# A change to a kernel

A Trainium2 kernel in raw Bass. Each change is traced through the code before it is run; then its result is given, and at the end why.

## The inputs

From the reference program:

~~~python
D_MODEL = 1024
BATCH = 1
SEQ = 1024
DEPTH = 1
DEC_BATCH = 8
DEC_SEQ = 8
PAST_LEN = 2048
PAGE_SIZE = 128
HEAD_DIM = 64
N_ATT_HEADS = 12
ATT_WIDTH = N_ATT_HEADS * HEAD_DIM
CONV_WIDTH = D_MODEL - ATT_WIDTH
MIX_WIDTH = ATT_WIDTH + CONV_WIDTH
CONV_K = 31
DILATED_BRANCHES = ((128, 1), (512, 4), (2048, 16))
MAX_WINDOW = 2048
N_BUCKETS = 32
MAX_EXACT = N_BUCKETS // 2
MAX_DISTANCE = 2048
N_MEM = 256
X_HEADS = 4
X_HEAD_DIM = D_MODEL // X_HEADS
D_FF = -(-(8 * D_MODEL) // (3 * 256)) * 256
EPS = 1e-6
ATT_SCALE = HEAD_DIM ** -0.5
X_SCALE = X_HEAD_DIM ** -0.5
kernel_name = 'hybrid_dilated_conformer_decoder_step'
_drawn_inputs = setup_inputs
def setup_inputs(seed: int = 0) -> dict:
    key = jax.random.key(seed)
    ks = jax.random.split(key, 32)
    f32 = jnp.float32
    buf_len = min(MAX_WINDOW, PAST_LEN)
    def nrm(k, shape, scale=1.0):
        return jax.random.normal(k, shape, f32) * scale
    def gain(k, shape):
        return 1.0 + 0.05 * jax.random.normal(k, shape, f32)
    return {
        'x_prompt': nrm(ks[0], (BATCH, SEQ, D_MODEL)),
        'x_sample': nrm(ks[1], (DEC_BATCH, DEC_SEQ, D_MODEL)),
        'mem_prompt': nrm(ks[2], (BATCH, N_MEM, D_MODEL)),
        'cache_win_k': nrm(ks[3], (DEPTH, DEC_BATCH, buf_len, N_ATT_HEADS, HEAD_DIM)),
        'cache_win_v': nrm(ks[4], (DEPTH, DEC_BATCH, buf_len, N_ATT_HEADS, HEAD_DIM)),
        'cache_conv': nrm(ks[5], (DEPTH, DEC_BATCH, CONV_K - 1, CONV_WIDTH), 0.5),
        'cache_mem_k': nrm(ks[6], (DEPTH, DEC_BATCH, N_MEM, X_HEADS, X_HEAD_DIM)),
        'cache_mem_v': nrm(ks[7], (DEPTH, DEC_BATCH, N_MEM, X_HEADS, X_HEAD_DIM)),
        'rpb_table': nrm(ks[8], (N_BUCKETS, N_ATT_HEADS), 0.5),
        'norm_mix_g': gain(ks[9], (DEPTH, D_MODEL)),
        'w_in': nrm(ks[10], (DEPTH, D_MODEL, 3 * ATT_WIDTH + 2 * CONV_WIDTH), D_MODEL ** -0.5),
        'conv_w': nrm(ks[11], (DEPTH, CONV_K, CONV_WIDTH), CONV_K ** -0.5),
        'conv_b': nrm(ks[12], (DEPTH, CONV_WIDTH), 0.02),
        'conv_ln_g': gain(ks[13], (DEPTH, CONV_WIDTH)),
        'conv_ln_b': nrm(ks[14], (DEPTH, CONV_WIDTH), 0.02),
        'w_out': nrm(ks[15], (DEPTH, MIX_WIDTH, D_MODEL), MIX_WIDTH ** -0.5),
        'norm_x_g': gain(ks[16], (DEPTH, D_MODEL)),
        'norm_mem_g': gain(ks[17], (DEPTH, D_MODEL)),
        'w_xq': nrm(ks[18], (DEPTH, D_MODEL, X_HEADS * X_HEAD_DIM), D_MODEL ** -0.5),
        'w_xk': nrm(ks[19], (DEPTH, D_MODEL, X_HEADS * X_HEAD_DIM), D_MODEL ** -0.5),
        'w_xv': nrm(ks[20], (DEPTH, D_MODEL, X_HEADS * X_HEAD_DIM), D_MODEL ** -0.5),
        'w_xo': nrm(ks[21], (DEPTH, X_HEADS * X_HEAD_DIM, D_MODEL), (X_HEADS * X_HEAD_DIM) ** -0.5),
        'norm_ffn_g': gain(ks[22], (DEPTH, D_MODEL)),
        'w_ffn_gate': nrm(ks[23], (DEPTH, D_MODEL, D_FF), D_MODEL ** -0.5),
        'w_ffn_up': nrm(ks[24], (DEPTH, D_MODEL, D_FF), D_MODEL ** -0.5),
        'w_ffn_down': nrm(ks[25], (DEPTH, D_FF, D_MODEL), D_FF ** -0.5),
        'norm_final_g': gain(ks[26], (D_MODEL,)),
    }
def setup_inputs(seed=0):
    import zlib
    import numpy as np
    out = dict(_drawn_inputs(seed))
    spreads = {}
    factors = {'conv_b': 4.631, 'conv_ln_g': 2.787, 'conv_ln_b': 8.0, 'norm_x_g': 8.0}
    for name, (base, spread) in spreads.items():
        noise = np.random.default_rng([zlib.crc32(name.encode()), seed]).standard_normal(out[name].shape)
        drawn = base * np.exp(spread * noise) if base else spread * noise
        out[name] = __import__('jax').numpy.asarray(drawn.astype(out[name].dtype))
    for name, factor in factors.items():
        out[name] = (out[name] * factor).astype(out[name].dtype)
    return out
~~~

## The kernel

This version passes the check below. Parts that the changes do not touch are left out, as marked.

~~~python
import math
from contextlib import ExitStack
import numpy as np
import concourse.bass as bass
from concourse import mybir
F32 = mybir.dt.float32
F32R = mybir.dt.float32r
ALU = mybir.AluOpType
ACT = mybir.ActivationFunctionType
AX = mybir.AxisListType
P = 128
D = 1024
# ... lines 13 to 50 left out
def layer_step(nc, A):
    ctx = ExitStack()
    with ctx:
# ... lines 54 to 321 left out
        xq_ready = sem("xq_ready")
        xq_done = sem("xq_done")
        xs_ready = sem("xs_ready")
        xmx_done = sem("xmx_done")
        xe_done = sem("xe_done")
        xn_done = sem("xn_done")
        xt_turned = sem("xt_turned")
        xt_done = sem("xt_done")
        xv_ready = sem("xv_ready")
        xv_hi = sem("xv_hi")
        xv_lo = sem("xv_lo")
        c_in = [sem(f"c_in{i}") for i in range(5)]
        cq_ready = sem("cq_ready")
        xf_full = [sem(f"xf_full{i}") for i in range(2)]
        xf_free = [sem(f"xf_free{i}") for i in range(2)]
        cs_ready = sem("cs_ready")
        c_act = sem("c_act")
        c_dve = sem("c_dve")
        co_hi = sem("co_hi")
        def own_head(h, src):
            return src[:, 0:2 * P].rearrange("p (c b r) -> p c b r", c=2, b=4)[:, :, :, NI * h:NI * h + NI]
        f_ready = sem("f_ready")
        f_tanh = sem("f_tanh")
        f_gate = sem("f_gate")
        f_gated = sem("f_gated")
        f_silu = sem("f_silu")
        f_whole = sem("f_whole")
        f_factor = sem("f_factor")
        f_hi = sem("f_hi")
        f_lo = sem("f_lo")
        d_ready = sem("d_ready")
        d_added = sem("d_added")
        y_scaled = sem("y_scaled")
        y_turned = [sem(f"y_turned{i}") for i in range(2)]
        y_done = [sem(f"y_done{i}") for i in range(2)]
        def proj_products(slot, rhs_hi, rhs_lo, groups, banks, chunks=KC):
            out = []
            for g, (t0, n) in enumerate(groups):
                for kc in range(chunks):
                    for m, (w, r) in enumerate(((w_hi, rhs_hi), (w_hi, rhs_lo), (w_lo, rhs_hi))):
                        out.append((g, banks[g][:, 0:n], w[slot][:, kc * P:(kc + 1) * P],
                                    r[:, kc, t0:t0 + n], kc == 0 and m == 0,
                                    kc == chunks - 1 and m == 2))
            return out
        TURNS = ((0, 3), (3, 6), (6, 9))
        FACTOR_BANKS = (bank[6], bank[7], bank[5])
        GLU = [(n, g) for g in range(3) for n in range(2)] + [(n, g) for n in range(2, 4) for g in range(3)]
        TURN_AFTER = {(0, 0): 3, (0, 2): 4, (1, 1): 5, (1, 2): 6, (2, 1): 7, (2, 2): 8}
        def glu_out(e):
            n, g = GLU[e]
            return (t_done if n % 2 else a_done), 3 * (n // 2) + g + 1
        def glu_count(e):
            return sum(g < 2 for n, g in GLU[:e + 1])
        QKV = range(FIRST_QKV, FIRST_QKV + 3 * PAIRS)
        CONV_TILES = 12
        CONV_UNITS = [(tap, c) for tap in range(TAPS) for c in range(2)]
        SUM_TILE, SQ_TILE = FIRST_QKV + 12, FIRST_QKV + 15
        def conv_units(n, g):
            at = 3 * (n - FIRST_QKV) + g
            if at >= 3 * CONV_TILES:
                return range(0)
            return range(len(CONV_UNITS) * at // (3 * CONV_TILES), len(CONV_UNITS) * (at + 1) // (3 * CONV_TILES))
        def turned_in(n):
            c, which = divmod(n - 1 - FIRST_QKV, 3)
            return (c, which) if n > FIRST_QKV and which < 2 else None
        STEPS, UNITS = 4 * PAIRS, 2 * PAIRS
        def chunks(d):
            a = d % 4
            return [(h, 0, 0, (a + 1) * P, 0, a, h) for h in range(2)] \
                + [(h, 1, (a + 1) * P, 512, 0, 7 - a, 2 + h) for h in range(2)] \
                + [(h, 2, (a + 1) * P + 512, (4 - a) * P, 512, 7 - a, h) for h in range(2)]
        def segment(d, s):
            a = d % 4
            return slice(0, (a + 1) * P) if s == 0 else slice((a + 1) * P, 9 * P)
        FILL = {}
# ... lines 397 to 418 stand in the diff
                for i in range(2, 4):
                    FILL["K1", u, i] = len(FILL)
        number("P", STEPS - 1, 5)
        number("O", STEPS - 1, 1)
        number("PS", UNITS - 1, 3)
        number("OS", UNITS - 1, 1)
        number("OT", UNITS - 1, 1)
        FILLS = [len(range(b, len(FILL), 3)) for b in range(3)]
        KEY_DMAS = (2, 2, 4)
        VALUE_DMAS = 6
        def member(u, g):
            return 2 * (u // 4) + g // 2, 2 * (u % 4) + g % 2
        def member_columns(g):
            return slice(P * (g // 2), P * (g // 2) + P)
        NEW_TILES = ((0, 4), (4, 8), (8, 11))
        XU = XH * QT
        def beside_step(v):
            n, odd = divmod(v, 2)
            parts = []
            if not odd and 1 <= n <= 8:
                parts.append(("S", n - 1, 0))
            if not odd and n in (5, 9):
                parts.append(("C", n // 9, 0))
            if n < 8:
                parts += [("K", n, 2 * odd), ("K", n, 2 * odd + 1)]
            elif 9 <= n < 17:
                parts.append(("W" if odd else "V", n - 9, 0))
            return parts
        XFILL = {}
        for v in range(XU + 2):
            for part in beside_step(v):
                if part[0] != "S":
                    XFILL[part] = len(XFILL)
        def xfill(kind, n, i=0):
            f = XFILL[kind, n, i]
            return bank[5 + f % 2], f % 2, f // 2
        def c_place(kind, n):
            return (n % 4, n // 4 + 1) if kind == "K" else ((4, 0, 1, 2)[n % 4], n // 4 + (3 if n % 4 else 1))
        block = ctx.enter_context(nc.Block())
        @block.sync
        def _(sp_):
            def hold(s, value):
                sp_.wait_ge(s, value)
                sp_.sem_inc(tick, 1)
            def load_w(n, src):
                slot, use = weight_turn(n)
                if n >= 2:
                    sp_.wait_ge(w_ready[slot], use - 1)
                sp_.dma_start(w_raw[slot][:, :].rearrange("p (k c) -> p k c", c=P), src)\
                   .then_inc(w_loaded[slot], 16)
            def w_cols(w, c0):
                return w[:, c0:c0 + P].rearrange("(k p) c -> p k c", p=P)
            x_p, x_s = A["x_prompt"], A["x_sample"]
            def load_x(t):
                if t < QT:
                    sp_.dma_start(x_nat[t], x_p[t * P:(t + 1) * P, :]).then_inc(x_in[t], 16)
                else:
                    sp_.dma_start(x_nat[t][0:TS, :], x_s).then_inc(x_in[t], 16)
            load_x(0)
            sp_.dma_start(g_mix[:, :], A["norm_mix_g"].partition_broadcast(P)).then_inc(gmix_loaded, 16)
            load_x(1)
            load_x(2)
            load_w(0, w_cols(A["w_in"], 3 * AW))
            load_w(1, w_cols(A["w_in"], 3 * AW + CW))
            for t in range(3, QT + 1):
                load_x(t)
            sp_.dma_start(table[:, :], A["rpb_table"].rearrange("b h -> h b"),
                           allow_slow_non_contiguous=True).then_inc(tab_loaded, 16)
            sp_.wait_ge(pool_step, 4)
            sp_.dma_start(vec_nat[0:TAPS, :], A["conv_w"]).then_inc(vec_loaded, 16)
            for r, name in ((32, "conv_b"), (33, "conv_ln_g"), (34, "conv_ln_b")):
                sp_.dma_start(vec_nat[r:r + 1, :], A[name]).then_inc(vec_loaded, 16)
            for r, name in ((0, "norm_x_g"), (8, "norm_ffn_g"), (16, "norm_final_g")):
                sp_.dma_start(gain_nat[r:r + KC, :], A[name]).then_inc(vec_loaded, 16)
            for g in range(2):
# ... lines 494 to 499 left out
            def load_qkv(n):
                c, which = divmod(n - FIRST_QKV, 3)
# ... lines 502 to 532 left out
            for n in range(FIRST_QKV + 3, FIRST_QKV + 3 * PAIRS):
                load_qkv(n)
                c, which = divmod(n - FIRST_QKV - 5, 3)
# ... lines 536 to 553 left out
            def cached(rows, u, b):
                p, e = divmod(u, 4)
# ... lines 556 to 578 left out
            def keys_turned(u, j):
                f = FILL[f"K{j}", u, 1 if j == 2 else 3]
# ... lines 581 to 611 left out
            for u in range(UNITS):
# ... lines 613 to 627 left out
                if u:
                    f = FILL["OS", u - 1, 0]
# ... lines 630 to 635 left out
                elif u == UNITS - 3:
# ... lines 637 to 654 left out
            f = FILL["OS", UNITS - 1, 0]
# ... lines 656 to 666 left out
            def load_c(kind, n):
                e, h = divmod(n, XH)
# ... lines 669 to 694 left out
            for n in range(8):
                if n == 0:
                    sp_.wait_ge(xs_ready, QT)
                elif n < 4:
# ... lines 699 to 746 left out
        def _(pool):
# ... lines 748 to 783 left out
            def spread_sums(d):
                if d:
                    f = FILL["P", d - 1, 4]
# ... lines 787 to 797 left out
            def split_m(i):
# ... lines 799 to 802 left out
                else:
                    f = FILL["OS", UNITS - 1, 0]
# ... lines 805 to 827 left out
        def _(pe):
# ... lines 829 to 892 left out
            for n in QKV:
# ... lines 894 to 896 left out
                for g, out, w, r, start, stop in proj_products(slot, h_hi, h_lo, GROUPS, banks):
# ... lines 898 to 900 left out
                    elif start:
# ... lines 902 to 905 left out
                    elif stop:
                        last.then_inc(w_used[slot], 1)
                    if not stop:
                        continue
                    if n == FIRST_QKV and g == 0:
                        pe.wait_ge(u_done, 6)
                        for c in range(2):
                            pe.transpose(bank[6][0:TS, c * P:(c + 1) * P], u_new[:, c, :], ident[:, :])
                            last = pe.transpose(bank[6][0:HIST, CW + c * P:CW + (c + 1) * P],
                                                u_p[:, c, TP:TP + HIST], ident[:, :])
                        last.then_inc(vec_turned, 1)
                    if turned_in(n):
                        turn_kv(*turned_in(n), g)
                    if n == SUM_TILE and g < 2:
                        if g == 0:
                            pe.wait_ge(kv_done, 2 * (n - FIRST_QKV))
                            pe.wait_ge(ln_step, 1)
                            ln_sum(y_conv, 0)
                            ln_sum(y_conv, 1)
                        else:
                            pe.wait_ge(ln_step, 3)
                            ln_sum(y_conv, 2)
                    if n == SQ_TILE and g < 2:
                        if g == 0:
                            pe.wait_ge(kv_done, 2 * (n - FIRST_QKV))
                            pe.wait_ge(ln_act, 2)
                            ln_sum(ln_sq, 0)
                            ln_sum(ln_sq, 1)
                        else:
                            pe.wait_ge(ln_act, 3)
                            ln_sum(ln_sq, 2)
            def fill(kind, at, i=0):
                f = FILL[kind, at, i]
                if f >= 3:
                    pe.wait_ge(t_free[f % 3], f // 3)
                return bank[4 + f % 3], t_full[f % 3]
            def emptied(kind, at, count):
                for i in range(max(0, count - 3), count):
                    f = FILL[kind, at, i]
                    pe.wait_ge(t_free[f % 3], f // 3 + 1)
            def turn_keys(u, j, fills):
                q = 3 * u + j
                if 0 in fills:
                    pe.wait_ge(kn_in[q % 2], 16 * sum(KEY_DMAS[p % 3] for p in range(q % 2, q + 1, 2)))
                for i in fills:
                    out, full = fill(f"K{j}", u, i)
                    for k in range(4):
                        g, t = (i, k) if j < 2 else (2 * i + k // 2, k % 2)
                        last = pe.transpose(out[:, k * P:(k + 1) * P], kb[q % 2][:, g % 2, t, member_columns(g)],
                                            ident[:, :])
                    last.then_inc(full, 1)
            def sample_scores(u, j):
                emptied(f"K{j}", u, 2 if j == 2 else 4)
                if 3 * u + j:
                    pe.wait_ge(sr_done, 3 * u + j)
                else:
                    pe.wait_ge(kv_done, 36)
                for g in range(4):
                    c, b = member(u, g)
                    keys = kt2[:, g, :] if j == 2 else kt01[:, g, :]
                    last = pe.matmul(bank[7][32 * g:32 * g + 32, 0:256 if j == 2 else 512], q_blk[:, c, b, :], keys,
                                     start=True, stop=True)
                if j == 2:
                    for g in (0, 2):
                        c, b = member(u, g)
                        last = pe.matmul(bank[7][32 * g:32 * g + 64, 256:256 + TS],
                                         q_blk[:, c, b:b + 2, :].rearrange("p b r -> p (b r)"),
                                         k_T[c][:, TP:T], start=True, stop=True)
                last.then_inc(st_ready, 1)
            def scores(d):
                c = d // 4
                for m, (h, _, _, n, key0, qb, at) in enumerate(chunks(d)):
                    if m >= 4:
                        pe.wait_ge(sc_free, 6 * d + m - 3)
                    elif d:
                        pe.wait_ge(sc_free, 6 * (d - 1) + (m + 5 if m < 2 else m + 1))
# ... lines 982 to 989 stand in the diff
                        h, at = divmod(k, 9)
                        last = pe.transpose(out[:, (k - 4 * i) * P:(k - 4 * i + 1) * P], sp[:, h, at * P:(at + 1) * P],
                                            ident[:, :])
                    if i == 4:
                        pe.wait_ge(rr_spread, 4 * d + 4)
                        for s in range(2):
                            last = pe.transpose(out[:, (2 + s) * P:(3 + s) * P], rrec[:, s, :], ident[:, :])
                    last.then_inc(full, 1)
            def values(d):
                c, a = divmod(d, 4)
                emptied("P", d, 5)
                out, full = fill("O", d)
                for s, qb in enumerate((a, 7 - a)):
                    for k in range(qb + 1):
                        for h in range(2):
                            at = 9 * h + (a + 1) * s + k
                            last = pe.matmul(out[HD * h:HD * h + HD, s * P:(s + 1) * P],
                                             v_nat[c][:, k, HD * h:HD * h + HD], p_T[:, at * P:(at + 1) * P],
                                             start=k == 0, stop=k == qb)
                last.then_inc(full, 1)
            def turn_sample_p(u, fills=range(3)):
                pe.wait_ge(sx_done, u + 1)
                for i in fills:
                    t0, t1 = NEW_TILES[i]
                    out, full = fill("PS", u, i)
                    for t in range(t0, t1):
                        n = P if t < KT else TS
                        last = pe.transpose(out[0:n, (t - t0) * P:(t - t0 + 1) * P], srow[:, t * P:t * P + n], ident[:, :])
                    last.then_inc(full, 1)
            def sample_values(u):
                emptied("PS", u, 3)
                last_unit = u == UNITS - 1
                pe.wait_ge(vn_in, 16 * VALUE_DMAS * (u + 1))
                if last_unit:
                    pe.wait_ge(vn_early_in, 16 * 2)
                out, full = fill("OS", u)
                for t in range(KT + 1):
                    for g in range(4):
                        c = member(u, g)[0]
                        place = vn_early if last_unit and t < EARLY else vn
                        keys = place[:, g % 2, t, member_columns(g)] if t < KT else vs_nat[:, c * P:(c + 1) * P]
                        last = pe.matmul(out[32 * g:32 * g + 32, 0:P], pT_s[:, t, 32 * g:32 * g + 32], keys,
                                         start=t == 0, stop=t == KT)
                last.then_inc(full, 1)
            def turn_sample_out(u):
                emptied("OS", u, 1)
                out, full = fill("OT", u)
                pe.transpose(out[:, 0:P], o_sb[:, :], ident[:, :]).then_inc(full, 1)
            pe.wait_ge(qkv_done, 9 * PAIRS)
# ... lines 1039 to 1053 stand in the diff
                    if u:
                        sample_values(u - 1)
                    sample_scores(u, 2)
                else:
                    sample_scores(u, 0)
                    turn_keys(u, 1, [0, 1])
                if d:
                    values(d - 1)
                if not second:
                    turn_keys(u, 1, [2, 3])
                if second and u:
                    turn_sample_out(u - 1)
            turn_p(STEPS - 1)
            values(STEPS - 1)
            turn_sample_p(UNITS - 1)
            sample_values(UNITS - 1)
            def turn_x_again(t):
                rows = P if t < QT else TS
                if t % 3 == 0:
                    pe.wait_ge(x_loaded[t // 3], 48)
                for j in range(2):
                    if t:
                        pe.wait_ge(xr_done[j], t)
                    for k in range(4):
                        last = pe.transpose(bank[6 + j][:, k * P:k * P + rows],
                                            x_again[t][0:rows, (4 * j + k) * P:(4 * j + k + 1) * P],
                                            ident[0:rows, 0:rows])
                    last.then_inc(xr_turned, 1)
            def turn_memory(t):
                pe.wait_ge(m_step, 6 + t)
                for j in range(2):
                    if t:
                        pe.wait_ge(m_lo_done, j + 1)
                    else:
                        pe.wait_ge(xr_done[j], QT + 1)
                    for k in range(4):
                        last = pe.transpose(bank[6 + j][:, k * P:(k + 1) * P],
                                            mn[t][:, (4 * j + k) * P:(4 * j + k + 1) * P], ident[:, :])
                    last.then_inc(m_turned, 1)
            def project_memory(j):
                slot, use = m_place("M", j)
                pe.wait_ge(w_ready[slot], use)
                if j < 2:
                    pe.wait_ge(m_lo_done, 4)
                else:
                    pe.wait_ge(m_kv_done, j - 1)
                if j == 7:
                    pe.wait_ge(n_rms, 2)
                for _, out, w, r, start, stop in proj_products(slot, m_hi, m_lo, ((0, NM),),
                                                               [bank[6 + j % 2]]):
                    last = pe.matmul(out, w, r, start=start, stop=stop)
                last.then_inc(w_used[slot], 1)
            def turn_mem(j):
                pe.wait_ge(m_read, j + 1)
                src = m_v[j // 2 % 2] if j % 2 else mk_T[:, j // 2, :]
                for t in range(2):
                    last = pe.transpose(bank[6 + j % 2][:, t * P:(t + 1) * P],
                                        src[:, t * P:(t + 1) * P], ident[:, :])
                last.then_inc(m_kv_turned, 1)
            def project(kind, j, ready, free, beside_it):
                slot, use = m_place(kind, j)
                pe.wait_ge(w_ready[slot], use)
                for g in range(3):
                    free(g)
                    products = proj_products(slot, g_hi, g_lo, GROUPS[g:g + 1], residual_banks[j % 2][g:g + 1])
                    for third in range(3):
                        for _, out, w, r, start, stop in products[8 * third:8 * third + 8]:
                            last = pe.matmul(out, w, r, start=start, stop=stop)
                        if third == 2:
                            last.then_inc(*((ready, 1) if g < 2 else (w_used[slot], 1)))
                        beside_it(g, third)
            def project_stream(n0, turns, step, rhs, banks, groups, free, ready, free_per, base=0):
                prods = [proj_products(s, *rhs, groups, banks[s]) for s in range(2)]
                ng = len(groups)
                with pe.Fori(0, turns) as i:
# ... lines 1129 to 1159 left out
            def project_out(j):
                def free(g):
                    if j == 0:
                        pe.wait_ge(cv_lo, KC * (g + 1))
                    elif j == 1:
# ... lines 1165 to 1181 left out
            def project_q(j):
                def free(g):
                    if j == 0:
                        pe.wait_ge(n_lo, KC * (g + 1))
                    elif j == 1:
# ... lines 1187 to 1199 left out
            for kind, j in M_TILES:
                if kind == "O":
                    project_out(j)
                elif kind == "M":
# ... lines 1204 to 1262 left out
            for v in range(XU + 3):
                if v < XU:
                    h, qb = divmod(v, QT)
# ... lines 1266 to 1293 left out
                for kind, n, i in beside_step(v):
                    if kind == "K":
                        turn_c_keys(n, i)
                    elif kind == "S":
                        c_scores(n)
                    elif kind == "C":
                        turn_c_p(n)
                    elif kind == "V":
# ... lines 1302 to 1326 left out
            def first_gate_up(n):
                for g in range(3):
                    pe.wait_ge(fn_lo, KC * (g + 1))
                    for k in range(2):
# ... lines 1331 to 1340 left out
                        elif (g, k) == (1, 1):
# ... lines 1342 to 1367 left out
            def turn_y(t, j):
# ... lines 1369 to 1371 left out
                elif j == 1 and t >= 3:
# ... lines 1373 to 1385 left out
                if t + 4 <= QT:
                    turn_y(t + 4, 0)
        @block.scalar
        def _(act):
            act.wait_ge(pool_step, 5)
            act.activation(first_root[:, :], eps[:, :], ACT.Sqrt)
            for t in range(QT + 1):
                rows, at = (P if t < QT else TS), slice(t, t + 1)
                act.wait_ge(x_in[t], 16)
                act.activation(squares_of_x[0:rows, :], x_nat[t][0:rows, :], ACT.Square,
                               accum_out=ssq[0:rows, at]).then_inc(x_rms, 1)
                act.wait_ge(x_rms, 2 * t + 1)
                act.activation(rms[0:rows, at], ssq[0:rows, at], ACT.Sqrt, bias=eps[0:rows, 0:1],
                               scale=1.0 / D).then_inc(x_rms, 1)
                for tt in ([t - 1] if t else []) + ([t] if t == QT else []):
                    n = P if tt < QT else TS
                    for j in range(2):
                        act.wait_ge(x_turned, 2 * tt + j + 1)
                        src = bank[4 + 2 * (tt % 2) + j][:, :].rearrange("p (k n) -> p k n", k=4)[:, :, 0:n]
                        act.activation(h_hi[:, 4 * j:4 * j + 4, tt * P:tt * P + n], src, ACT.Copy)\
                           .then_inc(hi_done, 1)
            for e, (n, g) in enumerate(GLU):
                slot, use = weight_turn(n)
                t0, w = GROUPS[g]
                if g < 2:
                    act.wait_ge(glu_ready, glu_count(e))
                else:
                    act.wait_ge(w_used[slot], use)
                if n >= 2:
                    act.wait_ge(u_done, g + 1)
                if n % 2 == 0:
                    act.activation(a_half[:, t0:t0 + w], bank[e % 4][:, 0:w], ACT.Copy, scale=0.5).then_inc(a_done, 1)
                else:
                    act.activation(tanh_g[:, t0:t0 + w], bank[e % 4][:, 0:w], ACT.Tanh, scale=0.5).then_inc(t_done, 1)
            act.wait_ge(vec_turned, 3)
            act.activation(us_nat[:, :], bank[6][0:TS, 0:CW], ACT.Copy).then_inc(un_done, 1)
            act.activation(up_nat[:, :], bank[6][0:HIST, CW:2 * CW], ACT.Copy).then_inc(un_done, 1)
            def read_kv(c, which, j):
                r = 6 * c + 3 * which + j
                src, (t0, t1) = bank[6 + r % 2], TURNS[j]
                act.wait_ge(kv_turned, r + 1)
                if r == 3:
                    act.wait_ge(s1a_over, 1)
                if not which and c and j == 0:
                    act.wait_ge(k_out, 16 * c)
                dst, new = (v_nat[c], vs_nat) if which else (k_nat, ks_nat)
                full = min(t1, QT)
                last = act.activation(dst[:, t0:full, :], src[:, 0:P * (full - t0)].rearrange("p (t c) -> p t c", c=P),
                                      ACT.Copy)
                if t1 > QT:
                    last = act.activation(new[0:TS, c * P:(c + 1) * P], src[0:TS, P * 2:P * 3], ACT.Copy)
                last.then_inc(kv_done, 1)
            def swish_half(c):
                for g, (t0, n) in enumerate(GROUPS):
                    act.wait_ge(ln_step, 10 + 3 * c + g + 1)
                    act.activation(ln_sq[:, c, t0:t0 + n], y_conv[:, c, t0:t0 + n], ACT.Identity,
                                   bias=half_vec[:, c, 1:2], scale=half_vec[:, c, 0:1]).then_inc(ln_act, 1)
                    act.wait_ge(ln_act, 5 + 2 * (3 * c + g) + 1)
                    act.activation(ln_th[c][:, t0:t0 + n], ln_sq[:, c, t0:t0 + n], ACT.Tanh).then_inc(ln_act, 1)
            for n in QKV:
                if n == SUM_TILE + 1:
                    for c in range(2):
                        act.wait_ge(ln_step, 6 + c)
                        act.activation(ln_sq[:, c, :], y_conv[:, c, :], ACT.Square).then_inc(ln_act, 1)
                if n == SQ_TILE:
                    for g, (t0, w) in enumerate(GROUPS):
                        act.wait_ge(ln_sums, 3 + g + 1)
                        act.activation(ln_sd[:, t0:t0 + w], bank[6 + g % 2][:, 0:w], ACT.Sqrt, bias=eps[:, 0:1],
                                       scale=1.0 / CW).then_inc(ln_act, 1)
                if turned_in(n):
                    for j in range(3):
                        read_kv(*turned_in(n), j)
                        if n == SQ_TILE + 1 and j < 2:
                            swish_half(j)
            def filled(kind, at, i=0):
# ... lines 1461 to 1477 stand in the diff
            def softmax(d):
                for e in range(4):
                    h, s = e % 2, e // 2
                    act.wait_ge(nm_ready, 4 * d + e + 1)
                    act.activation(sp[:, h, segment(d, s)], sp[:, h, segment(d, s)], ACT.Exp, bias=nmax[:, h, s:s + 1],
                                   accum_out=rsum[:, h, s:s + 1]).then_inc(ex_done, 1)
            def sample_softmax(u):
                act.wait_ge(snm_done, 2 * u + 2)
                act.activation(srow[:, :], srow[:, :], ACT.Exp, bias=snm[:, 0:1], accum_out=srs[:, 0:1])\
                   .then_inc(sx_done, 1)
            def turned_sample_p(u):
                for i, (t0, t1) in enumerate(NEW_TILES):
                    src, free = filled("PS", u, i)
                    full = min(t1, KT)
                    last = act.activation(pT_s[:, t0:full, :], src[:, 0:(full - t0) * P]
                                          .rearrange("p (t n) -> p t n", n=P), ACT.Copy)
                    if t1 > KT:
                        last = act.activation(pT_s[0:TS, KT, :], src[0:TS, (KT - t0) * P:(KT - t0 + 1) * P], ACT.Copy)
                    last.then_inc(free, 1)
            for d in range(STEPS):
# ... lines 1498 to 1508 stand in the diff
            sample_softmax(UNITS - 1)
            turned_sample_p(UNITS - 1)
            def attended_hi(g):
                t0, n = GROUPS[g]
                for k in range(KC):
                    act.activation(g_hi[:, k, t0:t0 + n], xT[:, k, t0:t0 + n], ACT.Copy).then_inc(cv_hi, 1)
            act.wait_ge(ln_step, 22)
            act.wait_ge(v_out, 96)
            f = FILL["O", STEPS - 1, 0]
            act.wait_ge(t_free[f % 3], f // 3 + 1)
            attended_hi(0)
            attended_hi(1)
            f = FILL["OT", UNITS - 1, 0]
            act.wait_ge(t_free[f % 3], f // 3 + 1)
            attended_hi(2)
            for t in range(QT + 1):
                n = P if t < QT else TS
                if t in (0, 2, 5):
                    act.wait_ge(cv_lo, KC * (1 + (0, 2, 5).index(t)))
                act.wait_ge(xr_turned, 2 * t + 1)
                act.activation(xT[:, 0:4, t * P:t * P + n],
                               bank[6][:, :].rearrange("p (k n) -> p k n", k=4)[:, :, 0:n],
                               ACT.Copy).then_inc(xr_done[0], 1)
            act.wait_ge(m_in, 48)
            for t in range(2):
                if t:
                    act.wait_ge(m_step, 2 * t)
                act.activation(tools_x["sq"][0][:, 0:D], mn[t], ACT.Square, accum_out=m_ssq[:, t:t + 1]).then_inc(m_step, 1)
                act.wait_ge(m_step, 2 * t + 1)
                act.activation(m_rms[:, t:t + 1], m_ssq[:, t:t + 1], ACT.Sqrt, bias=eps[:, 0:1], scale=1.0 / D)\
                   .then_inc(m_step, 1)
            def square(tools, turn, i, s):
                act.wait_ge(r_added, 6 * i + (30 * turn + 6 + 3 * s + 3))
                act.sem_inc(tick, 1)
                act.activation(tools["sq"][s][:, :], xT[:, 2 * i + s, :], ACT.Square).then_inc(r_squared, 1)
            def squares(tools, turn):
                with act.Fori(0, KC // 2) as i:
                    for s in range(2):
                        square(tools, turn, i, s)
            def root(tools, turn):
                act.wait_ge(n_sum, turn + 1)
                for a, z, n in ((0, QT, P), (QT, QT + 1, TS)):
                    act.activation(tools["rms"][0:n, a:z], bank[7][0:n, a:z], ACT.Sqrt, bias=eps[0:n, 0:1],
                                   scale=1.0 / D).then_inc(n_rms, 1)
            act.wait_ge(m_step, 4)
            def memory_hi(t):
                for j in range(2):
                    act.wait_ge(m_turned, 2 * t + j + 1)
                    act.activation(m_hi[:, 4 * j:4 * j + 4, t * P:(t + 1) * P],
                                   bank[6 + j][:, :].rearrange("p (k n) -> p k n", k=4), ACT.Copy).then_inc(m_hi_done, 1)
            def read_memory(j):
                slot, use = m_place("M", j)
                act.wait_ge(w_used[slot], use)
                src = bank[6 + j % 2][:, 0:NM]
                act.activation(m_v[j // 2 % 2][:, :] if j % 2 else mk_T[:, j // 2, :], src, ACT.Copy)\
                   .then_inc(m_read, 1)
            for kind, j in M_TILES[:M_TILES.index(("O", KC - 1))]:
                if (kind, j) == ("O", 2):
                    memory_hi(0)
                    memory_hi(1)
                if kind == "O":
                    square(tools_x, 0, j // 2, j % 2)
                else:
                    read_memory(j)
            for g, (t0, n) in enumerate(GROUPS):
                if g == 2:
                    for m in turned_beside(("Q", 0)):
                        read_memory(m)
                act.wait_ge(r_added, 3 * KC + 3 + g + 1)
                for k in range(KC):
                    act.activation(g_hi[:, k, t0:t0 + n], xT[:, k, t0:t0 + n], ACT.Copy,
                                   scale=gains[:, k:k + 1]).then_inc(n_hi, 1)
            square(tools_x, 0, KC // 2 - 1, 1)
            root(tools_x, 0)
# ... lines 1583 to 1602 left out
            def c_out_hi(n):
                e, h = divmod(n, XH)
# ... lines 1605 to 1609 left out
            for v in range(XU + 4):
# ... lines 1611 to 1628 left out
                for kind, n, i in beside_step(v):
                    if kind == "K" and i % 2 == 0:
                        read_c_keys(n, i)
                    elif kind == "S" and n % XH == XH - 1:
                        c_exp(n // XH)
                    elif kind == "C":
                        read_c_p(n)
                    elif kind == "W":
# ... lines 1637 to 1697 left out
        def _(dve):
# ... lines 1699 to 1773 left out
            def read_qkv(n, g):
                c, which = divmod(n - FIRST_QKV, 3)
# ... lines 1776 to 1786 left out
                elif which == 0:
# ... lines 1788 to 1790 left out
                elif g < 2:
# ... lines 1792 to 1838 left out
            for n in QKV:
                for g in range(3):
# ... lines 1841 to 1848 left out
                    if n == SUM_TILE:
# ... lines 1850 to 1852 left out
                        elif g == 1:
                            centre(2)
                    if n == SQ_TILE:
# ... lines 1856 to 1858 left out
                        elif g == 2:
# ... lines 1860 to 1863 left out
                    elif n == SQ_TILE + 1:
# ... lines 1865 to 1868 left out
            def filled(kind, at, i=0):
                f = FILL[kind, at, i]
# ... lines 1871 to 1884 left out
            def turned_keys(u, j, fills):
                for i in fills:
                    src, free = filled(f"K{j}", u, i)
                    dve.tensor_copy(kt01[:, i, :], src[:, :]).then_inc(free, 1)
            def bias_scores(d):
                if d % 4 == 0:
                    dve.wait_ge(strip_loaded, 32 * (d // 4 + 1))
                for m, (h, s, at, n, key0, qb, of) in enumerate(chunks(d)):
# ... lines 1893 to 1900 left out
                    elif m >= 4:
# ... lines 1902 to 1934 left out
            def read_values(d):
                c, a = divmod(d, 4)
# ... lines 1937 to 1945 left out
            def read_sample(u):
                p, e = divmod(u, 4)
# ... lines 1948 to 1955 left out
            for d in range(STEPS):
                u, second = divmod(d, 2)
                if not second:
                    turned_keys(u, 0, range(4))
                if u and not second:
                    inverse_sample_sum(u - 1)
                bias_scores(d)
                bias_sample(u, 1 if second else 0)
                if second:
# ... lines 1965 to 1975 left out
                if not second:
                    turned_keys(u, 1, [2, 3])
                if second and u:
# ... lines 1979 to 2137 left out
            def c_out_lo(n):
                e, h = divmod(n, XH)
# ... lines 2140 to 2150 left out
            for v in range(XU + 5):
# ... lines 2152 to 2166 left out
                for kind, n, i in beside_step(v):
                    if kind == "K" and i % 2:
                        read_c_keys(n, i)
                    elif kind == "S" and n % XH == XH - 1:
                        c_max(n // XH)
                    elif kind == "C":
                        c_inverse(n)
                    elif kind == "V":
                        read_c_values(n)
                    elif kind == "W":
# ... lines 2177 to 2207 left out
            def gate(n, i=None):
                base, first_ch = (0, 0) if i is None else (4, 2)
                at = lambda v, per: v if i is None else per * i + v
                for ch in range(2):
                    for k in range(2):
                        slot, use = weight_turn(n + 2 * ch + k, i, 6)
                        for g, (t0, w) in enumerate(GROUPS):
# ... lines 2215 to 2217 left out
                            elif g < 2:
# ... lines 2219 to 2254 left out
            def add_down(n, i=None):
                for r in range(24):
                    k, rr = divmod(r, 12)
# ... lines 2258 to 2264 left out
                    o, g = divmod(r, 3)
# ... lines 2266 to 2333 left out
~~~

## The check

Each version is built for the chip and then run in the instruction-level simulator with its race detector on. The run must end, and the outputs must be finite and agree with the reference within bounds. A version can fail by a data race, a semaphore race, a deadlock, NaN or inf, wrong values, a read of memory that it has not written, or a refusal by the build. The simulator fills memory that was never written with NaN and refuses most reads of bytes that still belong to an earlier tile.

## Change 1, to the kernel above

~~~diff
--- before.py
+++ after.py
@@ -397,22 +397,28 @@
         def number(kind, at, count):
             for i in range(count):
                 FILL[kind, at, i] = len(FILL)
+        def first_fills(d):
+            u, second = divmod(d, 2)
+            if not d:
+                return [("K0", 0, i) for i in range(4)]
+            p = [("P", d - 1, i) for i in range(5)]
+            if second:
+                k = [("K2", u, i) for i in range(2)]
+                return p[0:2] + k[0:1] + p[2:4] + k[1:2] + p[4:5]
+            k = [("K0", u, i) for i in range(4)]
+            s = [("PS", u - 1, i) for i in range(3)]
+            return [p[0], k[0], p[1], k[1], p[2], k[2], p[3], k[3], p[4]] + s
         for d in range(STEPS):
             u, second = divmod(d, 2)
-            if d:
-                number("P", d - 1, 5)
+            for kind, at, i in first_fills(d):
+                FILL[kind, at, i] = len(FILL)
             if second:
-                number("K2", u, 2)
                 if u:
                     number("OS", u - 1, 1)
                 number("O", d - 1, 1)
                 if u:
                     number("OT", u - 1, 1)
             else:
-                for i in range(4):
-                    FILL["K0", u, i] = len(FILL)
-                    if u and i < 3:
-                        FILL["PS", u - 1, i] = len(FILL)
                 number("K1", u, 2)
                 if d:
                     number("O", d - 1, 1)
@@ -982,8 +988,8 @@
                     half = slice(HD * h, HD * h + HD)
                     pe.matmul(bank[at][:, 0:n], q_T[c][half, qb * P:(qb + 1) * P], k_T[c][half, key0:key0 + n],
                               start=True, stop=True).then_inc(sc_ready, 1)
-            def turn_p(d):
-                for i in range(5):
+            def turn_p(d, fills=range(5)):
+                for i in fills:
                     pe.wait_ge(ex_done, 4 * d + (3 if i < 2 else 4))
                     out, full = fill("P", d, i)
                     for k in range(4 * i, min(18, 4 * i + 4)):
@@ -1039,15 +1045,13 @@
             pe.wait_ge(kv_done, 6 * PAIRS)
             for d in range(STEPS):
                 u, second = divmod(d, 2)
-                if d:
-                    turn_p(d - 1)
-                if second:
-                    turn_keys(u, 2, [0, 1])
-                else:
-                    for i in range(4):
-                        turn_keys(u, 0, [i])
-                        if u and i < 3:
-                            turn_sample_p(u - 1, [i])
+                for kind, at, i in first_fills(d):
+                    if kind == "P":
+                        turn_p(at, [i])
+                    elif kind == "PS":
+                        turn_sample_p(at, [i])
+                    else:
+                        turn_keys(at, int(kind[1]), [i])
                 scores(d)
                 if second:
                     sample_scores(u, 1)
@@ -1461,17 +1465,17 @@
                 f = FILL[kind, at, i]
                 act.wait_ge(t_full[f % 3], f // 3 + 1)
                 return bank[4 + f % 3], t_free[f % 3]
-            def turned_p(d):
-                for i in range(5):
+            def turned_p(d, fills=range(5)):
+                for i in fills:
                     src, free = filled("P", d, i)
                     if i == 4 and d:
                         f = FILL["O", d - 1, 0]
                         act.wait_ge(t_free[f % 3], f // 3 + 1)
                     act.activation(p_T[:, 4 * i * P:4 * i * P + 512], src[:, :], ACT.Copy).then_inc(free, 1)
-            def turned_last_keys(u):
+            def turned_last_keys(u, fills):
                 if u:
                     act.wait_ge(st_ready, 3 * u)
-                for i in range(2):
+                for i in fills:
                     src, free = filled("K2", u, i)
                     act.activation(kt2[:, 2 * i:2 * i + 2, :].rearrange("p b n -> p (b n)"), src[:, :], ACT.Copy)\
                         .then_inc(free, 1)
@@ -1498,11 +1502,14 @@
                 u, second = divmod(d, 2)
                 if u and not second:
                     sample_softmax(u - 1)
-                if d:
+                if second:
+                    turned_p(d - 1, [0, 1])
+                    turned_last_keys(u, [0])
+                    turned_p(d - 1, [2, 3])
+                    turned_last_keys(u, [1])
+                    turned_p(d - 1, [4])
+                elif u:
                     turned_p(d - 1)
-                if second:
-                    turned_last_keys(u)
-                elif u:
                     turned_sample_p(u - 1)
                 softmax(d)
             turned_p(STEPS - 1)
~~~

### Trace

1. The hunks, in order.
   - `first_fills(d)` and the numbering loop renumber FILL, which maps each turn to PSUM bank `4 + f % 3`, to `t_full[f % 3]`/`t_free[f % 3]`, and to count `f // 3`.
   - `turn_p` gains `fills`.
   - The PE step loop issues turns by walking `first_fills(d)`.
   - On ACT, `turned_p` and `turned_last_keys` gain `fills`.
   - The ACT loop interleaves P and K2 in odd steps; even steps stay P, then PS.
   - No tensor, shape or semaphore is added.

2. Does the PE issue order equal the numbering?
   - d=0: K0 takes f=0..3, then K1 f=4,5. There is no O, so K1's last two are f=6,7.
   - d=1: P0=8, P1=9, K2_0=10, P2=11, P3=12, K2_1=13, P4=14, O(0)=15.
   - d=2: P0=16, K0_0=17, P1=18, K0_1=19, P2=20, K0_2=21, P3=22, K0_3=23, P4=24, PS0..2=25..27, then K1 28,29, O 30, K1 31,32.
   - PE walks the same list, then calls `scores`, `sample_scores` and the unchanged tail in the numbered order. In odd steps that tail is OS, O, OT.
   - The last step, STEPS-1, is odd and takes the seven-entry form. `turn_p(STEPS - 1)` follows with its default range, matching `number("P", STEPS - 1, 5)`.
   The orders agree.

3. Can a count on a shared `t_free[b]` be met by the wrong consumer? PE waits `pe.wait_ge(t_free[f % 3], f // 3)` before filling. At f=19 (bank 5) it waits for 6, meaning f=1,4,...,16 have all been freed. Only one fill per bank is outstanding, so the next increment can come only from that fill's reader, ACT or DVE. `t_full` likewise cannot pass a count before the earlier fill is freed. Each count names one fill.

4. `emptied` waits only for the last three fills of a kind. Do interleaved fills leave an earlier one uncovered?
   - P in an even step has offsets 0,2,4,6,8, residues 0,2,1,0,2. The waited offsets are 4,6,8; offset 0 shares its bank with 6, and 2 with 8.
   - P in an odd step has offsets 0,1,3,4,6, residues 0,1,0,1,0. The waited 3,4,6 cover 0 through 3 or 6, and 1 through 4.
   - K0 in an even step has offsets 1,3,5,7, residues 1,0,2,1. The waited 3,5,7 cover 1 through 7.
   - K2 and PS wait for all their fills, and K1 keeps its own pattern.
   Every skipped fill sits below a waited count on its own bank.

5. Can ACT and PE wait on each other?
   - Odd d: PE issues P0 P1 K2_0 P2 P3 K2_1 P4, and ACT reads P 0,1, K2 0, P 2,3, K2 1, P 4. The orders are identical.
   - ACT's `st_ready, 3 * u` is met by `sample_scores(u - 1, 2)`, issued in step 2u-1. At d=3, u=1, it needs 3, raised in step 1.
   - Even d: ACT reads P0..4, then PS0..2, the order in which PE issues those kinds. DVE reads K0_0..3.
   - At d=2, f=19 needs P0 (f=16) freed by ACT; f=20 needs K0_0 (f=17) freed by DVE; f=21 needs P1 (f=18) freed by ACT. Each wait points back in the list.

6. Can ACT be late at even d through `sample_softmax(u - 1)`? It waits for `snm_done` of 2u. Previously PE issued all of P(d-1) before the first K0, and ACT ran this softmax before reading any P. DVE starts step d by waiting for K0. So the DVE work behind this count already had to precede its step-d K0 wait. The same holds for whatever `rr_spread` needs for P4. Moving K0 earlier only relaxes DVE's side.

7. P4 on ACT waits for O(d-2)'s `t_free` (the argument is d-1). O(d-2) is filled by `values` in step d-1 and is an earlier fill. The exact DVE line calling `read_values` is omitted, but O(d-2) is numbered before every step-d fill on its bank. No backward dependency arises.

8. Keys arriving: `if 0 in fills: pe.wait_ge(kn_in[...])` still runs for the first of the single-element calls, and later calls follow on PE. K0 now waits after P0 rather than P4. Could SP need P1..P4 before sending those keys? The printed SP uses of FILL are `keys_turned` (K entries) and OS; none names P. K0_3 and K2_1 stay the last key turns, so the `3` and `1` indices there still mean buffer finished. The bodies are omitted.

9. Buffers reused on PE order.
   - `p_T`: ACT writes P0 of step d-1 after its `t_full`. That transpose follows `values(d-2)` on PE, and the Trainium skill's tensor page states that matmuls start and complete in program order.
   - `kt2`: the `st_ready` wait still stands before each write, including K2_0.
   - `kt01`: DVE's K0 write waits for a transpose issued after `sample_scores(u-1, 1)`.

10. The even step loses an implied order. Previously DVE's K0_3 wait implied that P0..4 and PS0..2 had been turned; now P4 and all PS come later. Can DVE overwrite `sp` or `srow` under those transposes? `bias_scores(d)` consumes banks from `scores(d)`, whose `sc_ready` increments follow P4 and PS on PE. `bias_sample(u, 0)` consumes bank 7 from `sample_scores(u, 0)`, whose `st_ready` increment follows PS as well. To read a product, DVE must wait for it, and that wait covers the transposes.

11. A narrower case remains: `inverse_sample_sum(u - 1)` runs just after K0. Before, PS0 preceded K0_1, so K0's arrival also implied PE's `sx_done` wait had passed. That no longer holds; the function's own wait on `sx_done` before reading `srs` would give the order directly. Its body is omitted, and no printed line shows the wait missing.

12. `pT_s` is written by ACT after PS fills, later than before. Its previous reader, `sample_values(u - 2)`, lies in step d-1 ahead on PE. Its next reader waits through `emptied("PS", u, 3)`. No access is exposed.

13. Weighing: numbering, issue order, reader order and bank coverage agree at the first, middle and last steps. The riskiest new access is the later `srow` transpose before DVE rewrites it, closed by `last.then_inc(st_ready, 1)` in `sample_scores`. The only residual doubt is a possible race on `srs` behind an omitted line. The forecast is a pass.

Verdict before the run: it passes the check (chance of passing: 84 in 100).

### Result

The version passed the check. It also gave the right result on a Trainium2 chip.

## Why change 1 passed

A near version deadlocked:

~~~text
DeadlockException: Deadlock detected!
simulate(): machine quiescent with 37 timeline(s) still parked — deadlock:
  core 0 I-10771: parked on SemWait { wait: SyncWait { sync_type: semaphore, id: 170, ant_name: Some("t_full2"), wait_mode: sem_ge_imm, wait_value: Some(5), wait_reg: None }, receive_overhead_ns: 8 }
  core 0 I-12681: parked on SemWait { wait: SyncWait { sync_type: semaphore, id: 162, ant_name: Some("sc_ready"), wait_mode: sem_ge_imm, wait_value: Some(7), wait_reg: None }, receive_overhead_ns: 7 }
[cut]
~~~

From that version to this one:

~~~diff
--- before.py
+++ after.py
@@ -408,5 +408,5 @@
             k = [("K0", u, i) for i in range(4)]
             s = [("PS", u - 1, i) for i in range(3)]
-            return [p[0], k[0], p[1], k[1], p[2], p[3], k[2], p[4], s[0], k[3], s[1], s[2]]
+            return [p[0], k[0], p[1], k[1], p[2], k[2], p[3], k[3], p[4]] + s
         for d in range(STEPS):
             u, second = divmod(d, 2)
@@ -1466,6 +1466,6 @@
                 act.wait_ge(t_full[f % 3], f // 3 + 1)
                 return bank[4 + f % 3], t_free[f % 3]
-            def turned_p(d):
-                for i in range(5):
+            def turned_p(d, fills=range(5)):
+                for i in fills:
                     src, free = filled("P", d, i)
                     if i == 4 and d:
@@ -1473,8 +1473,8 @@
                         act.wait_ge(t_free[f % 3], f // 3 + 1)
                     act.activation(p_T[:, 4 * i * P:4 * i * P + 512], src[:, :], ACT.Copy).then_inc(free, 1)
-            def turned_last_keys(u):
+            def turned_last_keys(u, fills):
                 if u:
                     act.wait_ge(st_ready, 3 * u)
-                for i in range(2):
+                for i in fills:
                     src, free = filled("K2", u, i)
                     act.activation(kt2[:, 2 * i:2 * i + 2, :].rearrange("p b n -> p (b n)"), src[:, :], ACT.Copy)\
@@ -1503,9 +1503,12 @@
                 if u and not second:
                     sample_softmax(u - 1)
-                if d:
+                if second:
+                    turned_p(d - 1, [0, 1])
+                    turned_last_keys(u, [0])
+                    turned_p(d - 1, [2, 3])
+                    turned_last_keys(u, [1])
+                    turned_p(d - 1, [4])
+                elif u:
                     turned_p(d - 1)
-                if second:
-                    turned_last_keys(u)
-                elif u:
                     turned_sample_p(u - 1)
                 softmax(d)
~~~

The place where this could most easily have broken is an odd step, where ACT reads both P and K2 from the three banks that PE fills in turn. `first_fills(1)` numbers P0=8, P1=9, K2_0=10, P2=11, P3=12, K2_1=13, P4=14. K2_0 and K2_1 share index 1 (10 % 3 = 13 % 3 = 1), so PE may fill K2_1 only when `t_free[1]` reaches 13 // 3 = 4, which needs K2_0 read.

The near version kept the old ACT order: all of `turned_p(d - 1)`, then `turned_last_keys(u)`. ACT then waits for P4, 14 % 3 = 2 and 14 // 3 + 1 = 5, exactly the printed `t_full2` wait of 5. PE cannot reach P4, likely parked on `t_free1` (that line is cut). The printed `sc_ready` wait of 7 is the first product of `scores(1)`, which PE never issued.

This version reads P 0,1, K2 0, P 2,3, K2 1, P 4, the order of PE's list, so K2_0 is freed before f=13 needs it. The rule comes from the code: each reader must drain its fills in an order compatible with the issue order. The near version's different even-step list was not reached at this stop, so its effect is not run.

The trace in hindsight. Step 5 decided it: "The orders are identical" for ACT and PE in odd steps, and that is the line the near version lacked. The counts in steps 2 to 4 recompute correctly.

Step 9 is false in one place: "the `st_ready` wait still stands before each write". It sits under `if u:`, so at u=0 there is no such wait, and `kt2` then has no earlier reader.

Step 13's "only residual doubt" is false: steps 7, 8 and 10 also lean on left-out bodies, and Pool's `spread_sums`, which uses `FILL["P", d - 1, 4]`, was not traced. Step 11's doubt over `srs` rests on a left-out line. The simulator's pass shows no race on `srs` there, and the chip run gave the right result.

To carry over. When turns of several kinds through a small ring of banks are renumbered, check that each engine reads its own fills in the issue order, and that no fill waits on a bank whose reader is still waiting for a later fill.
